# A change to a kernel

A Trainium2 kernel in Tile for eight cores. Each change is traced through the code before it is run; then its result is given, and at the end why.

## The inputs

From the reference program:

~~~python
D_MODEL = 1024
BATCH = 1
SEQ = 512
DEPTH = 1
D_MIX = D_MODEL
D_SSM = D_MIX // 2
D_FNO = D_MIX - D_SSM
SSM_GROUP = 16
N_SSM_GROUPS = D_SSM // SSM_GROUP
SSM_STATE = 64
N_FOURIER_GROUPS = 4
FOURIER_GROUP = D_FNO // N_FOURIER_GROUPS
DT_MIN = 1e-3
DT_MAX = 1e-1
PEER_HEADS = 8
PEER_NKEYS = 128
PEER_EXPERTS = PEER_NKEYS * PEER_NKEYS
PEER_TOPK = 16
PEER_QDIM = 256
PEER_HALF = PEER_QDIM // 2
PEER_BLOCK = 128
RMS_EPS = 1e-6
kernel_name = "hybrid_s5_fnet_peer_encoder_block"
~~~

The reference program's inputs, by name, type and shape, before any split over the cores:

~~~text
x: bfloat16 [1, 512, 1024]
norm1_g: bfloat16 [1, 1024]
w_in: bfloat16 [1, 1024, 1024]
ssm_a_re: bfloat16 [1, 2, 32, 64]
ssm_a_im: bfloat16 [1, 2, 32, 64]
ssm_log_step: bfloat16 [1, 2, 32]
ssm_b_re: bfloat16 [1, 2, 32, 64, 16]
ssm_b_im: bfloat16 [1, 2, 32, 64, 16]
ssm_c_re: bfloat16 [1, 2, 32, 16, 64]
ssm_c_im: bfloat16 [1, 2, 32, 16, 64]
ssm_d: bfloat16 [1, 32, 16]
w_glu: bfloat16 [1, 512, 512]
w_fourier: bfloat16 [1, 4, 128, 128]
w_out: bfloat16 [1, 1024, 1024]
norm2_g: bfloat16 [1, 1024]
w_query: bfloat16 [1, 1024, 2048]
sub_keys: bfloat16 [1, 8, 2, 128, 128]
expert_u: bfloat16 [1, 16384, 1024]
expert_v: bfloat16 [1, 16384, 1024]
final_g: bfloat16 [1024]
~~~

## The kernel

This version passes the check below. Parts that the changes do not touch are left out, as marked.

~~~python
import math
import ml_dtypes
import numpy as np
import concourse.bass as bass
from concourse import mybir
A = mybir.AluOpType
AF = mybir.ActivationFunctionType
BF = mybir.dt.bfloat16
F32 = mybir.dt.float32
U32 = mybir.dt.uint32
ET = mybir.EngineType
U16 = mybir.dt.uint16
PSUM = bass.MemoryType.PSUM
G8 = [list(range(8))]
ALL8 = ("core_a", "core_b", "hbm")
MAGIC = 12582912.0
NEG = -3.0e38
SEGS = [(0, 1, 16), (1, 1, 8), (2, 2, 5), (4, 4, 3), (8, 8, 1)]
NCAND = sum(n * m for _, n, m in SEGS)
def input_shard_spec():
    return {
        "x": (None, ALL8, None),
# ... lines 23 to 36 left out
def _consts():
# ... lines 38 to 62 left out
    bo = (n[:, None] // 4 == n[None, :] // 4) / 1024.0
    cf = bo.astype(np.float32)
    return cbf, tab, cf, kidx.astype(bf)
def kernel(tc, ins, outs):
    nc = tc.nc
    V, P, S, T = nc.vector, nc.gpsimd, nc.scalar, nc.tensor
# ... lines 69 to 75 left out
    SIZE = {BF: 2, F32: 4, U32: 4}
    def bc(ap, dim, shape):
        return ap.unsqueeze(dim).to_broadcast(shape)
    def pe_t(o, i, idn):
        T.transpose(o, i, idn)
    with (
# ... lines 82 to 84 left out
        tc.tile_pool(name="ps", bufs=2, space=PSUM) as pp,
        tc.tile_pool(name="dr", bufs=1, space=bass.MemoryType.DRAM) as dp,
        tc.manual_schedule(engines={ET.PE, ET.Activation, ET.DVE, ET.Pool}),
    ):
        def ps_tp():
            return pp.tile([128, 1024], BF, name="tp", tag="tp")
        def ps_mm():
            return pp.tile([128, 512], F32, name="mm", tag="mm")
        def ps_acc(dt=F32):
            return pp.tile([128, 512 if dt == F32 else 1024], dt, name="acc", tag="acc", bufs=4)
        def warm(n):
            w_ = pp.tile([128, 512], F32, name="wm", tag="tp")
            for _ in range(n):
                T.matmul(w_[:, 0:512], lhsT=ident, rhs=cbf[:, 0:512], start=True, stop=True)
        class Region:
            def __init__(self, off, size):
                self.off, self.end = off, off + size
                self.cur = off
            def tile(self, name, shape, dt=F32):
                n = SIZE[dt]
                for d in shape[1:]:
                    n *= d
                n = (n + 31) // 32 * 32
                assert self.cur + n <= self.end, (name, self.cur + n - self.end)
                t_ = sp.tile(shape, dt, name=name, offset=self.cur)
                self.cur += n
                return t_
            def sub(self, size):
                r = Region(self.cur, size)
                self.cur += size
                assert self.cur <= self.end
                return r
            def again(self):
                return Region(self.off, self.end - self.off)
        class Exchange:
            def __init__(self, outs_, n=1):
                self.cm = tc.collective(replica_groups=G8, shared_outs=[o[:] for o in outs_], sems=n)
                self.cc, self.outs, self.n = self.cm.__enter__(), outs_, []
            def send(self, dst, src, **kw):
                self.n.append(self.cc.remote_dma_broadcast_einops(
                    dst, src, remote_sem=self.cc.sems[len(self.n)], **kw))
            def close(self):
                for sem, n, o in zip(self.cc.sems, self.n, self.outs):
                    self.cc.wait_inc(sem, n, acquire=[o[:]])
                self.cm.__exit__(None, None, None)
        mem = Region(0, 207 * 1024 + 864)
        K = 1024
        cbf = mem.tile("cbf", [128, 820], BF)
        cf = mem.tile("cf", [128, 128])
        pm = mem.tile("pm", [128, 64])
        ck = mem.tile("ck", [128, 328], BF)
        ident = cbf[:, 0:128]
        ut_off = mem.cur
        UT = mem.tile("UT", [128, 8, 2048], BF)
        h2T = mem.tile("h2T", [128, 8, 64], BF)
        x2 = mem.tile("x2", [128, 512])
        gfin = mem.tile("gfin", [64, 256], BF)
        mhalf = mem.tile("mhalf", [128, 4])
        kiota = mem.tile("kiota", [128, 128], U32)
        rH, rV, rU, rQ, rS, rW, rG, rT, rX = (
            mem.sub(8 * K), mem.sub(32 * K), mem.sub(32 * K), mem.sub(36 * K), mem.sub(5 * K),
            mem.sub(16 * K), mem.sub(8 * K), mem.sub(8 * K), mem.sub(8 * K))
        rM = mem
        x2d = dp.tile([64, 1024], F32, name="x2d")
        bm = rH.tile("bm", [128, 4, 2, 2, 128], BF)
        h1x = [rV.tile(f"h1x{i}", [128, 8, 64, 4], BF) for i in range(2)]
        win_s = rV.tile("win_s", [128, 8, 64], BF)
        win_f = rV.tile("win_f", [128, 8, 128], BF)
        winT = rV.tile("winT", [128, 1024], BF)
        W = rV.tile("W", [128, 8, 128], BF)
        rWt = rV.sub(4 * 2304)
        wtmp = [rWt.tile(f"w{i}", [128, 4, 9, 16]) for i in range(4)]
        wc = rV.tile("wc", [128, 4, 2, 8, 16], BF)
        rVa = rV.sub(4 * K + 640)
        rVc = rQ.again()
        U = [rU.tile(f"U{i}", [128, 4, 1024], BF) for i in range(4)]
        wq = rS.tile("wq", [128, 8, 256], BF)
        sk = rS.tile("sk", [128, 2, 128], BF)
        skT = rS.tile("skT", [128, 2, 128], BF)
        wout = rW.tile("wout", [128, 8, 1024], BF)
        wglu = rG.tile("wglu", [128, 4, 512], BF)
        tab = rT.tile("tab", [128, 4, 2, 257], BF)
        mixT = rT.tile("mixT", [128, 8, 64], BF)
        rXa = rX.again()
        rXh = rX.again()
        xo64 = rXh.tile("xo64", [64, 1024], BF)
        h1n = rXh.tile("h1n", [64, 1024], BF)
        h1T = rXh.tile("h1T", [128, 2, 64, 4], BF)
        Wp = rS.again().tile("Wp", [128, 8, 4, 48], BF)
        xown = rM.tile("xown", [128, 512], BF)
        rMr = rM.sub(3 * K + 512)
        rMt = rM.sub(2 * K)
        are = rM.tile("are", [128, 4], BF)
        aim = rM.tile("aim", [128, 4], BF)
        br = rM.tile("br", [128, 2, 4, 16], BF)
        cl = rM.tile("cl", [128, 2, 2, 64], BF)
        dv = rM.tile("dv", [128, 4], BF)
        grow = [rM.tile(f"grow{i}", [8, 128], BF) for i in range(2)]
        g12 = rM.tile("g12", [128, 16], BF)
        g1, g2 = g12[:, 0:8], g12[:, 8:16]
        gf4 = rM.tile("gf4", [4, 256], BF)
        wf_raw = rM.tile("wf_raw", [128, 64], BF)
        ztab = rM.tile("ztab", [128, 2])
        lsr8 = rM.tile("lsr8", [128, 8], BF)
        nc.sync.dma_start(out=xo64[:], in_=x)
        nc.scalar.dma_start(out=lsr8[:], in_=bc(ins["ssm_log_step"][0].rearrange("d g -> (d g)"), 0, [128, 8]))
        nc.gpsimd.dma_start(out=ck[:], in_=ck_d[:])
        for eng, t_, nm in ((nc.sync, aim, "ssm_a_im"), (nc.gpsimd, are, "ssm_a_re")):
            eng.dma_start(
                out=t_[:].rearrange("p (d q) -> p d q", d=2),
                in_=ins[nm][0].rearrange("d (q g) p -> (g p) d q", g=2),
            )
        V.memset(ztab[:], 0.0)
        V.memset(dv[:], 0.0)
        S.activation(ztab[:, 1:2], ztab[:, 0:1], AF.Exp)
        nc.sync.dma_start(out=cbf[:], in_=cbf_d[:])
        nc.gpsimd.dma_start(out=grow[0][:], in_=ins["norm1_g"][0].rearrange("(a p) -> a p", p=128))
        for ri, nm in ((0, "ssm_c_re"), (1, "ssm_c_im")):
            nc.gpsimd.dma_start(out=cl[:, ri, 0, :], in_=ins[nm][0].rearrange("d g c p -> (d g c) p"))
        P.memset(mhalf[:], -0.5)
        epst = rM.tile("epst", [128, 1])
        P.memset(epst[:], 1e-6)
        pid = nc.sync.partition_id()
        w_in = ins["w_in"][0].rearrange("(a p) c -> p a c", p=128)
        gpair = nc.s_assert_within((pid >> 1) * 128 + 512, 512, 896,
                                   skip_runtime_bounds_check_because="pid < 8")
        nc.sync.dma_start(out=win_s[:], in_=w_in[:, :, bass.ds(pid * 64, 64)])
        ex0 = Exchange(h1x, 2)
        for ri, nm in ((0, "ssm_b_re"), (1, "ssm_b_im")):
            nc.sync.dma_start(
                out=br[:, ri].rearrange("p (d q) c -> p d q c", d=2),
                in_=ins[nm][0].rearrange("d (q g) p c -> (g p) d q c", g=2),
            )
        nc.sync.dma_start(out=win_f[:], in_=w_in[:, :, bass.ds(gpair, 128)])
        nc.sync.dma_start(out=wf_raw[:], in_=ins["w_fourier"][0, 0])
        for g in range(2):
            nc.sync.dma_start(out=dv[g * 64:g * 64 + 16], in_=ins["ssm_d"][0].rearrange("g c -> c g"))
        ue = ins["expert_u"][0].rearrange("(b i p) d -> b i p d", p=128, i=4)
        def after(dma, inst):
            tc.add_manual_dep(dma.ins, inst.ins.name,
                              mybir.DependencyInfo(mybir.DependencyClass.Sync, mybir.DependencyReason.DATA),
                              reason="keeps the DMA queues free for an exchange")
        def load_u(b, inst=None, i0=0, i1=4):
            for i in range(i0, i1):
                d_ = nc.sync.dma_start(out=U[b][:, i, :], in_=ue[b, i])
                if inst is not None:
                    after(d_, inst)
        def ut(n):
            tpu_ = ps_acc(BF)
            for a in range(8):
                pe_t(tpu_[:, a * 128:(a + 1) * 128], U[n // 4][:, n % 4, a * 128:(a + 1) * 128], ident)
            return lambda evac: evac(out=UT[:, :, n * 128:(n + 1) * 128],
                                     in_=tpu_[:].rearrange("p (a k) -> p a k", a=8))
        st = rM.tile("st", [128, 4, 2, 64], BF)
        V.memset(bm[:], 0.0)
        V.memset(Wp[:], 0.0)
        V.memset(st[:], 0.0)
        step = rM.tile("step", [128, 4])
        ar = rM.tile("ar", [128, 4])
        at = rM.tile("at", [128, 4])
        den = rM.tile("den", [128, 2, 4])
        tm = rM.tile("tm", [128, 4])
        ari = rM.tile("ari", [128, 2, 4])
        kix = ck[:].rearrange("p (a k) -> p a k", a=4)
        mag = rM.tile("mag", [128, 4, 20])
        junk = rMt.again().tile("junk", [64, 1024], BF)
        s1 = rM.tile("s1", [64, 2])
        r1 = rM.tile("r1", [64, 1])
        S.activation(junk[:, 0:512], xo64[:, 0:512], AF.Square, accum_out=s1[:, 0:1])
        V.scalar_tensor_tensor(out=junk[:, 512:1024], in0=xo64[:, 512:1024], scalar=1.0, in1=xo64[:, 512:1024],
                               op0=A.mult, op1=A.mult, accum_out=s1[:, 1:2])
        for g in range(2):
            S.activation(step[g * 64:g * 64 + 64, :].rearrange("p (d q) -> p d q", d=2),
                         lsr8[g * 64:g * 64 + 64].rearrange("p (d q g) -> p d q g", d=2, g=2)[:, :, :, g], AF.Exp)
        V.tensor_scalar(out=r1[:], in0=s1[:, 0:1], scalar1=s1[:, 1:2], scalar2=1.0 / 1024, op0=A.add, op1=A.mult)
        V.tensor_scalar(out=r1[:], in0=r1[:], scalar1=1e-6, scalar2=None, op0=A.add)
        V.tensor_tensor(out=ar[:], in0=are[:], in1=step[:], op=A.mult)
        V.tensor_tensor(out=mag[:], in0=bc(ar[:], 2, [128, 4, 20]), in1=kix[:, :, 0:20], op=A.mult)
        V.scalar_tensor_tensor(out=at[:], in0=aim[:], scalar=1.0 / (2 * math.pi), in1=step[:],
                               op0=A.mult, op1=A.mult)
        S.activation(mag[:], mag[:], AF.Exp)
        S.activation(ztab[:, 1:2], ztab[:, 0:1], AF.Sin)
        def trig(reg, lo_, n):
            an = reg.tile(f"an{n}", [128, 2, 4, n])
            rnd = reg.tile(f"rnd{n}", [128, 2, 4, n])
            return (
                lambda e: e.tensor_tensor(out=an[:, 0], in0=bc(at[:], 2, [128, 4, n]),
                                          in1=kix[:, :, lo_:lo_ + n], op=A.mult),
                lambda e: e.tensor_scalar(out=an[:, 1], in0=an[:, 0], scalar1=0.25, scalar2=None, op0=A.add),
                lambda e: e.tensor_scalar(out=rnd[:], in0=an[:], scalar1=MAGIC, scalar2=MAGIC, op0=A.add,
                                          op1=A.subtract),
                lambda e: e.tensor_tensor(out=an[:], in0=an[:], in1=rnd[:], op=A.subtract),
                lambda dst: S.activation(dst[:], an[:], AF.Sin, scale=6.2831845),
            )
        trs = rM.tile("trs", [128, 2, 4, 18])
        trr = rMr.tile("trr", [128, 2, 4, 64])
        ts_ = trig(rVa.again(), 0, 18)
        tr_ = trig(rVc, 18, 64)
        aord = (0, 1, 4, 5, 2, 3, 6, 7)
        tpg = ps_acc(BF)
        pe_t(tpg[:, 0:8], grow[0][:], ident[0:8, 0:8])
        P.tensor_tensor(out=r1[:], in0=r1[:], in1=mhalf[0:64, 0:1], op=A.pow)
        ts_[0](V)
        V.tensor_scalar(out=h1n[:], in0=xo64[:], scalar1=r1[:], scalar2=None, op0=A.mult)
        ts_[1](V)
        V.tensor_copy(out=g12[:, 0:8], in_=tpg[:, 0:8])
        ts_[2](V)
        ts_[3](V)
        ts_[4](trs)
        p1, p2, ws, rbc = [rXa.tile(nm, [128, 4, 2, 64]) for nm in ("p1", "p2", "ws", "rbc")]
        P.tensor_copy(out=rbc[:].rearrange("p a r n -> p a (r n)"), in_=bc(mag[:, :, 19], 2, [128, 4, 128]))
        P.memset(rbc[:, :, :, 0:1], 0.0)
        P.tensor_copy(out=Wp[:, :, :, 16:32], in_=win_s[:].rearrange("p a (x c) -> p a x c", x=4))
        tpi = [ps_tp(), ps_tp()]
        for a in aord:
            o = (a // 4 * 2 + a % 2) * 64
            pe_t(tpi[a % 4 // 2][:, o:o + 64], h1n[:, a * 128:(a + 1) * 128], ident[0:64, 0:64])
        for i in range(2):
            h1dep = V.tensor_tensor(
                out=h1T[:, i].rearrange("p t (h j) -> p h j t", h=2),
                in0=tpi[i][:, 0:256].rearrange("p (h j t) -> p h j t", h=2, j=2),
                in1=bc(g1.rearrange("p (h j) -> p h j", h=2)[:, :, 2 * i:2 * i + 2], 3, [128, 2, 2, 64]), op=A.mult)
        for i in range(2):
            ex0.send(h1x[i][:].rearrange("p r t a -> p r (t a)"), h1T[:, i].rearrange("p t a -> p (t a)"),
                     repeat="R p f -> S p R f")
        ex0.close()
        V.tensor_tensor(out=den[:, 0], in0=are[:], in1=are[:], op=A.mult)
        V.tensor_tensor(out=tm[:], in0=aim[:], in1=aim[:], op=A.mult)
        V.tensor_tensor(out=den[:, 0], in0=den[:, 0], in1=tm[:], op=A.add)
        V.reciprocal(den[:, 0], den[:, 0])
        V.tensor_tensor(out=ari[:, 0], in0=are[:], in1=den[:, 0], op=A.mult)
        V.tensor_tensor(out=ari[:, 1], in0=aim[:], in1=den[:, 0], op=A.mult)
        S.copy(out=cl[:, :, 1, :], in_=cl[:, :, 0, :])
        for dh in range(2):
            S.copy(out=xown[dh * 64:(dh + 1) * 64, :], in_=xo64[:, dh * 512:(dh + 1) * 512])
        tr_[0](P)
        tr_[1](P)
        cw_ps = ps_acc()
        cw = rM.tile("cw", [128, 128], BF)
        tpw = [ps_acc(BF), ps_acc(BF)]
        for a in range(8):
            pe_t(tpw[a // 4][:, a % 4 * 128:(a % 4 + 1) * 128], win_f[:, a, :], ident)
        for i in range(2):
            S.copy(out=winT[:, i * 512:(i + 1) * 512], in_=tpw[i][:, 0:512])
        T.matmul(cw_ps[:, 0:64], lhsT=cbf[:, 128:256], rhs=wf_raw[:], start=True, stop=True)
        T.matmul(cw_ps[:, 64:128], lhsT=cbf[:, 256:384], rhs=wf_raw[:], start=True, stop=True)
        S.copy(out=cw[:], in_=cw_ps[:, 0:128])
        tpc = ps_acc(BF)
        for ri in range(2):
            pe_t(tpc[:, ri * 128:(ri + 1) * 128], cl[:, ri].rearrange("p a b -> p (a b)"), ident)
        dgd = rM.tile("dgd", [128, 2, 16], BF)
        for g in range(2):
            d64, d16 = slice(g * 64, g * 64 + 64), slice(g * 64, g * 64 + 16)
            P.tensor_tensor(out=dgd[d64], in0=bc(ident[d64, d16], 1, [64, 2, 16]),
                            in1=bc(dv[d64].rearrange("p (q g) -> p g q", g=2)[:, g], 2, [64, 2, 16]), op=A.mult)
        after(nc.sync.dma_start(out=grow[1][:], in_=ins["norm2_g"][0].rearrange("(a p) -> a p", p=128)), h1dep)
        for i in range(4):
            after(nc.sync.dma_start(out=tab[:, i], in_=tab_d[:, i]), h1dep)
        load_u(0, h1dep, 0, 2)
        after(nc.sync.dma_start(out=wglu[:], in_=ins["w_glu"][0].rearrange("(r p) c -> p r c", p=128)), h1dep)
        after(nc.sync.dma_start(out=gf4[:], in_=ins["final_g"].rearrange("(a n) -> a n", n=256)), h1dep)
        def load_w(dst, src, r, inst):
            after(nc.sync.dma_start(out=dst[:, r:r + 2, :], in_=src.rearrange("(a p) c -> p a c", p=128)[:, r:r + 2, :]),
                  inst)
        for r2_ in (4, 6, 2):
            load_w(wout, ins["w_out"][0], r2_, h1dep)
        load_u(0, h1dep, 2, 4)
        load_u(1, h1dep, 0, 2)
        pw = rM.tile("pw", [128, 2, 4, 18])
        npw = rM.tile("npw", [128, 2, 4, 9])
        V.tensor_tensor(out=pw[:, 1], in0=mag[:, :, 0:18], in1=trs[:, 0], op=A.mult)
        V.tensor_tensor(out=pw[:, 0], in0=mag[:, :, 0:18], in1=trs[:, 1], op=A.mult)
        t1 = rM.tile("t1", [128, 4, 4])
        cc_ = rM.tile("cc_", [128, 3, 4])
        V.tensor_tensor(out=t1[:, 1], in0=pw[:, 1, :, 17], in1=ari[:, 1], op=A.mult)
        V.tensor_tensor(out=t1[:, 3], in0=pw[:, 1, :, 17], in1=ari[:, 0], op=A.mult)
        V.scalar_tensor_tensor(out=t1[:, 0], in0=pw[:, 0, :, 17], scalar=-1.0, in1=ari[:, 0], op0=A.add, op1=A.mult)
        V.scalar_tensor_tensor(out=t1[:, 2], in0=pw[:, 0, :, 17], scalar=-1.0, in1=ari[:, 1], op0=A.add, op1=A.mult)
        V.tensor_tensor(out=cc_[:, 0], in0=t1[:, 0], in1=t1[:, 1], op=A.add)
        V.tensor_tensor(out=cc_[:, 2], in0=t1[:, 3], in1=t1[:, 2], op=A.subtract)
        V.tensor_tensor(out=cc_[:, 1], in0=t1[:, 2], in1=t1[:, 3], op=A.subtract)
        bb = rM.tile("bb", [128, 2, 4, 16])
        tb = rM.tile("tb", [128, 2, 4, 16])
        V.tensor_tensor(out=bb[:], in0=br[:], in1=cc_[:, 0].unsqueeze(1).unsqueeze(3).to_broadcast([128, 2, 4, 16]),
                        op=A.mult)
        V.tensor_tensor(out=tb[:], in0=br[:, ::-1], in1=bc(cc_[:, 1:3], 3, [128, 2, 4, 16]), op=A.mult)
        S.activation(npw[:], pw[:, :, :, 0:9], AF.Copy, scale=-1.0)
        V.tensor_tensor(out=bb[:], in0=bb[:], in1=tb[:], op=A.add)
        rVb = rVa.again()
        csel = rVb.tile("csel", [128, 2, 4, 16])
# ... lines 375 to 380 left out
        def outer(eng, o, scal, mat, n):
            eng.tensor_tensor(
                out=o, in0=bc(scal, 3, [128, 4, n, 16]), in1=bc(mat, 2, [128, 4, n, 16]), op=A.mult
            )
# ... lines 385 to 389 left out
        V.tensor_tensor(out=wc[:, :, 0], in0=w1, in1=w2, op=A.subtract)
        zc = rM.tile("zc", [128, 4, 128], BF)
        uT = rM.tile("uT", [128, 2, 2, 64], BF)
        ups = ps_acc()
        def umm(i, j0, j1):
            h = h1x[i][:].rearrange("p r (t tau lo) a -> p a tau lo r t", tau=4, lo=2)
# ... lines 396 to 407 left out
        def bmt(ri, cps):
            tpp = ps_tp()
            for i in range(8):
                dq, lo = i // 2, i % 2
                for g in range(2):
                    sl = slice(g * 64, (g + 1) * 64)
                    pe_t(tpp[sl, i * 64:(i + 1) * 64],
                         wc[sl, dq, ri, lo * 4:lo * 4 + 4, :].rearrange("p t c -> p (t c)"), ident[sl, sl])
            for g in range(2):
                sl = slice(g * 64, (g + 1) * 64)
                cps[g](out=bm[sl, :, ri, :, sl], in_=tpp[sl, 0:512].rearrange("p (a l k) -> p a l k", a=4, l=2))
        bbh = rM.tile("bbh", [128, 2, 4, 16], BF)
        S.copy(out=bbh[:], in_=bb[:])
        tt_ = rMt.again().tile("tt_", [128, 2, 2, 128], BF)
        tr_[2](V)
        V.tensor_tensor(out=wc[:, :, 1], in0=w3, in1=w4, op=A.add)
# ... lines 424 to 428 left out
        clm = rVb.tile("clm", [128, 4, 2, 9, 16], BF)
        rV2 = Region(rQ.off + 8 * K, 9 * K + 256)
        v1, v2, v3, v4 = [rV2.tile(f"v{i}", [128, 4, 9, 16]) for i in range(4)]
# ... lines 432 to 437 left out
        V.tensor_tensor(out=clm[:, 0:2, 0], in0=v1[:, 0:2], in1=v2[:, 0:2], op=A.subtract)
# ... lines 439 to 443 left out
        sinr = trr[:, 0]
        w2ps = [ps_acc(), ps_acc()]
        for a in range(8):
            T.matmul(w2ps[a // 4][:, (a % 4) * 128:(a % 4 + 1) * 128], lhsT=winT[:, a * 128:(a + 1) * 128], rhs=cw[:],
                     start=True, stop=True)
        xps = ps_mm()
        for d in range(2):
            for q in range(2):
                for ri in range(2):
                    dq = 2 * d + q
                    o = xps[:, (dq * 2 + ri) * 64:(dq * 2 + ri) * 64 + 64]
                    for lo in range(2):
                        r = uT[:, q, lo, :] if d == 0 else uT[:, q, lo, ::-1]
                        T.matmul(o, lhsT=bm[:, dq, ri, lo, :], rhs=r, start=lo == 0, stop=lo == 1)
        for h in range(2):
            S.copy(out=W[:, 4 * h:4 * h + 4, :], in_=w2ps[h][:].rearrange("p (a c) -> p a c", a=4))
        S.activation(ztab[:, 1:2], ztab[:, 0:1], AF.Gelu)
        fps = ps_mm()
        def four(tau):
            fs = []
            for cs in range(2):
                fs.append(lambda cs=cs: T.matmul(
                    fps[64:128, 0:257], lhsT=zc[:, tau, cs * 64:(cs + 1) * 64], rhs=tab[:, tau, cs, :],
                    start=tau == 0 and cs == 0, stop=tau == 3 and cs == 1))
                fs.append(lambda cs=cs: T.matmul(
                    fps[0:64, 0:255], lhsT=zn[:, tau, :] if cs else zc[:, tau, 0:64],
                    rhs=tab[:, tau, cs, 255:0:-1], start=tau == 0 and cs == 0, stop=tau == 3 and cs == 1))
            return fs
        zn = rT.tile("zn", [128, 4, 64], BF)
        def zmm(h):
            zcp = ps_acc()
            for m in range(2):
                for n, a in sorted(enumerate(aord), key=lambda p: p[1]):
                    T.matmul(zcp[:, m * 128:(m + 1) * 128],
                             lhsT=h1x[n // 4][:].rearrange("p r t a -> p a (r t)")[:, n % 4, (2 * h + m) * 128:(2 * h + m + 1) * 128],
                             rhs=W[:, a, :], start=a == 0, stop=a == 7)
            def evac():
                zv = zcp[:, 0:256].rearrange("p (t c) -> p t c", t=2)
                S.copy(out=zc[:, 2 * h:2 * h + 2], in_=zv)
                S.activation(zn[:, 2 * h:2 * h + 2], zv[:, :, 64:128], AF.Copy, scale=-1.0)
            return evac
        zev0 = zmm(0)
        zev0()
        zev1 = zmm(1)
        zev1()
        kps = [ps_acc(), ps_acc()]
        for g in range(4):
            q, g2_ = g % 2, g // 2
            sl = slice(g2_ * 64, (g2_ + 1) * 64)
            def lh(d, ri):
                return bbh[sl, ri, 2 * d + q, :]
            def rh(d, ri, k0, k1):
                return clm[sl, 2 * d + q, ri, k0:k1, :].rearrange("p k c -> p (k c)")
            o = kps[g2_][0:16, q * 256:q * 256 + 240]
            for ri in range(2):
                T.matmul(o[:, 128:240], lhsT=lh(0, ri), rhs=rh(0, ri, 1, 8), start=ri == 0, stop=ri == 1)
            for ri in range(2):
                T.matmul(o[:, 0:112], lhsT=lh(1, ri), rhs=rh(1, ri, 1, 8), start=ri == 0, stop=ri == 1)
            d16 = slice(g2_ * 64, g2_ * 64 + 16)
            T.matmul(o[:, 112:128], lhsT=ident[sl, d16], rhs=dgd[sl, q, :], start=True, stop=False)
            for ri in range(2):
                T.matmul(o[:, 112:128], lhsT=lh(0, ri), rhs=rh(0, ri, 0, 1), start=False, stop=False)
                T.matmul(o[:, 112:128], lhsT=lh(1, ri), rhs=rh(1, ri, 8, 9), start=False, stop=ri == 1)
        for f in four(0) + four(1) + four(2) + four(3):
            f()
        kb = rVb.tile("kb", [16, 4, 240], BF)
        for g in range(2):
            S.copy(out=kb[:, 2 * g:2 * g + 2], in_=kps[g][0:16, :].rearrange("p (q l) -> p q l", q=2)[:, :, 0:240])
        tpg2 = ps_tp()
        pe_t(tpg2[:, 0:8], grow[1][:], ident[0:8, 0:8])
        S.copy(out=g12[:, 8:16], in_=tpg2[:, 0:8])
        rWm = rWt.again()
        ysb = rWm.tile("ysb", [64, 8, 4, 16], BF)
        mix = rWm.tile("mix", [128, 8, 64], BF)
        tps = [ps_acc(), ps_acc()]
        for lo in range(2):
            for t2 in range(2):
                for g in range(2):
                    for th_ in range(2):
                        o = g * 64 + th_ * 32
                        w0 = (7 - 4 * th_ - 2 * t2 - lo) * 16
                        T.matmul(tps[lo][o:o + 32, 0:256].rearrange("p (q k) -> p q k", q=2),
                                 lhsT=cbf[0:16, 496 - 16 * t2:528 - 16 * t2], rhs=kb[:, 2 * g:2 * g + 2, w0:w0 + 128],
                                 start=t2 == 0, stop=t2 == 1)
        for lo in range(2):
            S.copy(out=tt_[:, :, lo, :], in_=tps[lo][:, 0:256].rearrange("p (q k) -> p q k", q=2))
        xv4 = xps[:].rearrange("p (a r n) -> p a r n", a=4, r=2)
        cosb = bc(cosr, 2, [128, 4, 2, 64])
        V.tensor_tensor(out=p1[:], in0=xv4, in1=cosb, op=A.mult)
        V.tensor_tensor(out=p2[:, :, 0, :], in0=xv4[:, :, 1, :], in1=sinr, op=A.mult)
        V.scalar_tensor_tensor(out=p2[:, :, 1, :], in0=xv4[:, :, 0, :], scalar=-1.0, in1=sinr,
                               op0=A.mult, op1=A.mult)
        V.tensor_tensor(out=p1[:], in0=p1[:], in1=p2[:], op=A.add)
        V.tensor_tensor_scan(out=ws[:].rearrange("p a r n -> p (a r n)"),
                             data0=rbc[:].rearrange("p a r n -> p (a r n)"),
                             data1=p1[:].rearrange("p a r n -> p (a r n)"),
                             initial=0.0, op0=A.mult, op1=A.add)
        q1 = p1
        q2 = p2
        V.tensor_tensor(out=q1[:], in0=ws[:], in1=cosb, op=A.mult)
        V.scalar_tensor_tensor(out=q2[:, :, 0, :], in0=ws[:, :, 1, :], scalar=-1.0, in1=sinr,
                               op0=A.mult, op1=A.mult)
        P.tensor_tensor(out=q2[:, :, 1, :], in0=ws[:, :, 0, :], in1=sinr, op=A.mult)
        V.tensor_tensor(out=st[:, 0:2, :, 1:64].rearrange("p a r n -> p (a r) n"),
                        in0=q1[:, 0:2, :, 0:63].rearrange("p a r n -> p (a r) n"),
                        in1=q2[:, 0:2, :, 0:63].rearrange("p a r n -> p (a r) n"), op=A.add)
        V.tensor_tensor(out=st[:, 2:4, :, 62::-1].rearrange("p a r n -> p (a r) n"),
                        in0=q1[:, 2:4, :, 0:63].rearrange("p a r n -> p (a r) n"),
                        in1=q2[:, 2:4, :, 0:63].rearrange("p a r n -> p (a r) n"), op=A.add)
        yps = [ps_mm(), ps_acc()]
        ys, yt = [], []
        for q in range(2):
            for ri in range(2):
                for d in range(2):
                    for g in range(2):
                        gs = slice(g * 64, g * 64 + 64)
                        ys.append(lambda q=q, g=g, gs=gs, d=d, ri=ri: T.matmul(
                            yps[g][0:64, q * 128:(q + 1) * 128], lhsT=st[gs, 2 * d + q, ri, :],
                            rhs=clm[gs, 2 * d + q, ri, 1 - d:9 - d, :].rearrange("p k c -> p (k c)"),
                            start=False, stop=q == 1 and d == 1 and ri == 1))
            for lo in range(2):
                for g in range(2):
                    gs = slice(g * 64, g * 64 + 64)
                    yt.append(lambda q=q, g=g, gs=gs, lo=lo: T.matmul(
                        yps[g][0:64, q * 128:(q + 1) * 128], lhsT=uT[gs, q, lo, :], rhs=tt_[gs, q, lo, :],
                        start=q == 0 and lo == 0, stop=False))
        for f in yt + [ys[i] for q_ in (0, 2) for i in (q_, q_ + 1, q_ + 4, q_ + 5, q_ + 8, q_ + 9, q_ + 12, q_ + 13)]:
            f()
        mixf = mix[64:128].rearrange("p s t -> p (s t)")
        S.copy(out=mixf[:, 0:257], in_=fps[64:128, 0:257])
        V.tensor_copy(out=mixf[:, 257:512], in_=fps[0:64, 0:255])
        for g in range(2):
            S.activation(ysb[:].rearrange("p t (q g) c -> p q g t c", g=2)[:, :, g],
                         yps[g][0:64, 0:256].rearrange("p (q t c) -> p q t c", q=2, t=8), AF.Gelu)
        ut(0)(V.tensor_copy)
        tpy = [ps_tp(), ps_tp()]
        for t in range(8):
            pe_t(tpy[t // 4][0:64, t % 4 * 64:(t % 4 + 1) * 64], ysb[:, t].rearrange("p g c -> p (g c)"), ident[0:64, 0:64])
        mixv = mix[0:64].rearrange("p s (c t) -> p s c t", t=8)
        S.copy(out=mixv[:, :, :, 0:4], in_=tpy[0][0:64, 0:256].rearrange("p (t s c) -> p s c t", t=4, s=8))
        e1dep = V.tensor_copy(out=mixv[:, :, :, 4:8],
                               in_=tpy[1][0:64, 0:256].rearrange("p (t s c) -> p s c t", t=4, s=8))
        ex1.send(mixT[:], mix[:], rearrange="R p S f -> S p R f")
        ex1.close()
        rHa = rH.again()
        h2x = [rHa.tile(f"h2x{i}", [128, 8, 4, 64], BF) for i in range(2)]
        def h2a(a):
            return h2x[a % 4 // 2][:, :, a // 4 * 2 + a % 2, :]
        ut(1)(S.copy)
        ut(2)(V.tensor_copy)
        ut3, ut4 = ut(3), ut(4)
        P.tensor_tensor(out=pm[:], in0=ident[:, 0:64], in1=ident[:, 64:128], op=A.add)
        P.iota(kiota[:], pattern=[[1, 128]], base=0, channel_multiplier=0)
        load_w(wout, ins["w_out"][0], 0, e1dep)
        load_u(1, e1dep, 2)
        for r2_ in (0, 4):
            load_w(wq, ins["w_query"][0], r2_, e1dep)
        load_u(2, e1dep, 0, 4)
        ex2 = Exchange(h2x, 2)
        rMr2 = rMr.again()
        sg = rMr2.tile("sg", [128, 4, 64], BF)
        y2 = rMr2.tile("y2", [128, 4, 64], BF)
        f2 = rMr2.tile("f2", [128, 4, 64], BF)
        for g in range(2):
            gs = slice(g * 64, g * 64 + 64)
            V.tensor_copy(out=y2[gs], in_=mixT[0:64, g::2, :])
        for g in range(2):
            V.tensor_copy(out=f2[g * 64:g * 64 + 64], in_=mixT[64:128, g::2, :])
        ut3(V.tensor_copy)
        gps = ps_mm()
        for j in range(4):
            for r in range(4):
                T.matmul(gps[:, j * 64:(j + 1) * 64], lhsT=wglu[:, r, j * 128:(j + 1) * 128],
                         rhs=y2[:, r, :], start=r == 0, stop=r == 3)
        S.activation(sg[:].rearrange("p j t -> p (j t)"), gps[:, 0:256], AF.Tanh, scale=0.5)
        ut4(S.copy)
        S.activation(ztab[:, 1:2], ztab[:, 0:1], AF.Sqrt)
        V.tensor_scalar(out=sg[:], in0=sg[:], scalar1=0.5, scalar2=0.5, op0=A.mult, op1=A.add)
        V.tensor_tensor(out=y2[:], in0=sg[:], in1=y2[:], op=A.mult)
        ops = [ps_mm(), ps_acc()]
        NS = ((0, 256), (256, 512))
        def proj(src, c0, nh):
            for j in (2, 3, 0, 1):
                for dh in range(2):
                    a0, a1 = NS[nh]
                    T.matmul(ops[nh][dh * 64:(dh + 1) * 64, 0:a1 - a0], lhsT=src[:, j, :],
                             rhs=wout[:, c0 + j, dh * 512 + a0:dh * 512 + a1], start=c0 + j == 6, stop=c0 + j == 1)
        proj(f2, 4, 0)
        proj(f2, 4, 1)
        proj(y2, 0, 0)
        proj(y2, 0, 1)
        s2 = rM.tile("s2", [128, 2])
        jk2 = rMr2.tile("jk2", [128, 512], BF)
        evs = []
        x2b = rMr2.tile("x2b", [128, 512], BF)
        x2g = rMr.again().tile("x2g", [128, 8, 64], BF)
        h2Tv = h2T[:].rearrange("p (i h j) t -> p i h j t", i=2, h=2)
        x2gv = x2g[:].rearrange("p (i h j) t -> p i h j t", i=2, h=2)
        tph = [ps_tp(), ps_tp()]
        sps = ps_mm()
        r2 = rM.tile("r2", [128, 64])
        for nh in range(2):
            ns = slice(*NS[nh])
            V.tensor_tensor(out=x2[:, ns], in0=ops[nh][:, 0:256], in1=xown[:, ns], op=A.add)
            S.activation(jk2[:, ns], x2[:, ns], AF.Square, accum_out=s2[:, nh:nh + 1])
            V.tensor_copy(out=x2b[:, ns], in_=x2[:, ns])
        evs.append(ut(5))
        for nh in range(2):
            for j in range(2 * nh, 2 * nh + 2):
                pe_t(tph[nh][:, j % 2 * 128:(j % 2 + 1) * 128], x2b[:, j * 128:(j + 1) * 128], ident)
            T.matmul(sps[:, 0:64], lhsT=s2[:, nh:nh + 1].to_broadcast([128, 128]), rhs=pm[:],
                     start=nh == 0, stop=nh == 1)
        evs.append(ut(6))
        S.activation(r2[:], sps[:, 0:64], AF.Sqrt, bias=epst[:], scale=1.0 / 1024)
        for i in range(2):
            V.tensor_tensor(
                out=x2gv[:, i],
                in0=tph[i][:, 0:256].rearrange("p (j h t) -> p h j t", j=2, h=2),
                in1=bc(g2.rearrange("p (h j) -> p h j", h=2)[:, :, 2 * i:2 * i + 2], 3, [128, 2, 2, 64]), op=A.mult)
        gfp = ps_acc()
        T.matmul(gfp[0:64, 0:256], lhsT=cbf[0:4, 624:688], rhs=gf4[:], start=True, stop=True)
        for ev in evs:
            ev(S.copy)
        V.reciprocal(r2[:], r2[:])
        for i in range(2):
            h2dep = V.tensor_tensor(out=h2T[:, 4 * i:4 * i + 4, :], in0=x2g[:, 4 * i:4 * i + 4, :],
                                    in1=bc(r2[:], 1, [128, 4, 64]), op=A.mult)
        for i in range(2):
            ex2.send(h2x[i][:].rearrange("p r a t -> p r (a t)"), h2Tv[:, i].rearrange("p h j t -> p (h j t)"),
                     repeat="R p f -> S p R f")
        ex2.close()
        rLt = Region(rW.off, 32 * K)
        KT = rLt.tile("KT", [128, 3, 64], BF)
        exk = Exchange([KT])
        for r2_ in (2, 6):
            load_w(wq, ins["w_query"][0], r2_, h2dep)
        after(nc.sync.dma_start(out=sk[:], in_=ins["sub_keys"][0, 0].rearrange("b k d -> k b d")), h2dep)
        load_u(2, h2dep, 4)
        load_u(3, h2dep)
        after(nc.sync.dma_start(out=cf[:], in_=cf_d[:]), h2dep)
        for dh in range(2):
            after(nc.sync.dma_start(out=x2d[:, dh * 512:(dh + 1) * 512], in_=x2[dh * 64:(dh + 1) * 64, :]), h2dep)
        Vs = Region(rV.off, 32 * K).tile("Vs", [128, 16, 1024], BF)
        ve = ins["expert_v"][0].rearrange("(i p) d -> i p d", p=128)
        for i in range(16):
            after(nc.sync.dma_start(out=Vs[:, i, :], in_=ve[i]), h2dep)
        for n in range(7, 8 + 4):
            ut(n)(S.copy if n in (7, 10) else V.tensor_copy)
        S.activation(ztab[:, 1:2], ztab[:, 0:1], AF.Gelu)
        S.copy(out=gfin[:], in_=gfp[0:64, 0:256])
        qT = rX.again().tile("qT", [128, 2, 512], BF)
        qps = [ps_mm(), ps_mm()]
        for i in range(2):
            for b in range(2):
                for a in aord[4 * i:4 * i + 4]:
                    T.matmul(qps[b][:].rearrange("p (r t) -> p r t", r=8), lhsT=wq[:, a, b * 128:(b + 1) * 128],
                             rhs=h2a(a), start=a == 0, stop=a == 7)
                if i == 1 and b == 0:
                    tps_ = ps_tp()
                    for b in range(2):
                        pe_t(tps_[:, b * 128:(b + 1) * 128], sk[:, b, :], ident)
                    V.tensor_copy(out=skT[:].rearrange("p b k -> p (b k)"), in_=tps_[:, 0:256])
        V.tensor_copy(out=qT[:, 0, :], in_=qps[0][:])
        S.copy(out=qT[:, 1, :], in_=qps[1][:])
        ut(12)(S.copy)
        scp = [ps_acc(), ps_acc()]
        for m in range(4):
            for b in range(2):
                c0 = (m % 2 * 2 + b) * 128
                T.matmul(scp[m // 2][:, c0:c0 + 128], lhsT=qT[:, b, m * 128:(m + 1) * 128], rhs=skT[:, b, :],
                         start=True, stop=True)
        iot = rS.again().tile("iot", [128, 128, 16], BF)
        P.iota(iot[:], pattern=[[1, 128], [0, 16]], base=0, channel_multiplier=0,
               allow_small_or_imprecise_dtypes=True)
        rUa = rU.again()
        ga = rUa.tile("ga", [128, 16, 512], BF)
        def pre_mm(e):
            pps = ps_acc() if e in (4, 5) else ps_mm()
            for a in range(8):
                T.matmul(pps[:].rearrange("p (r t) -> p r t", r=8), lhsT=UT[:, a, e * 128:(e + 1) * 128],
                         rhs=h2a(a), start=a == 0, stop=a == 7)
            return lambda: S.activation(ga[:, e, :], pps[:], AF.Gelu)
        def pre(e):
            pre_mm(e)()
        def lt(name, shape, dt=F32):
            return rLt.tile(name, shape, dt)
        E = lt("E", [128, 8, 128])
        M = lt("M", [128, 4, 2, 16])
# ... lines 732 to 738 left out
        def top16(n, dst, src, tmp, low):
            for i in range(n):
                V.max(dst(i)[:, 0:8], src(i))
            for i in range(n):
                V.match_replace(tmp(i), dst(i)[:, 0:8], src(i), low)
            for i in range(n):
                V.max(dst(i)[:, 8:16], tmp(i))
        for g0 in (0, 4):
            top16(4, lambda i: M[:, (g0 + i) // 2, i % 2, :], lambda i: E[:, g0 + i, :],
                  lambda i: E2[:, g0 + i, :], NEG)
        iu = lt("iu", [128, 4, 16], U32)
        ju = lt("ju", [128, 4, 16], U32)
        C = lt("C", [128, 4, NCAND])
        C2 = lt("C2", [128, 4, NCAND])
        PL = lt("PL", [128, 4, NCAND], U32)
        V.tensor_scalar(out=iu[:], in0=M[:, :, 0, :].bitcast(U32), scalar1=127, scalar2=22,
                        op0=A.bitwise_and, op1=A.logical_shift_left)
        V.tensor_scalar(out=ju[:], in0=M[:, :, 1, :].bitcast(U32), scalar1=127, scalar2=15,
                        op0=A.bitwise_and, op1=A.logical_shift_left)
        V.tensor_scalar(out=iu[:], in0=iu[:], scalar1=1 << 29, scalar2=None, op0=A.bitwise_or)
# ... lines 759 to 768 left out
        TT = lt("TT", [128, 4, 16])
        top16(4, lambda i: TT[:, i, :], lambda i: C[:, i, :], lambda i: C2[:, i, :], NEG)
        cs_ = [128, 4, NCAND]
        dd = lt("dd", cs_)
# ... lines 773 to 775 left out
        V.tensor_tensor(out=dd[:], in0=C[:], in1=TT[:, :, 0:1].to_broadcast(cs_), op=A.subtract)
# ... lines 777 to 781 left out
        for e in range(3, 7):
            pre(e)
            if e < 6:
                ut(10 + e)(S.copy)
        V.tensor_tensor(out=mk[:], in0=C[:], in1=TT[:, :, 15:16].to_broadcast(cs_), op=A.is_ge)
        V.tensor_tensor(out=dn[:], in0=th[:], in1=mk[:], op=A.mult)
        Z = lt("Z", [128, 4])
        V.tensor_reduce(out=Z[:], in_=dn[:], axis=mybir.AxisListType.X, op=A.add)
        V.reciprocal(Z[:], Z[:])
        gb = lt("gb", cs_, BF)
        V.tensor_tensor(out=gb[:], in0=dn[:], in1=bc(Z[:], 2, cs_), op=A.mult)
        gu = lt("gu", cs_, U32)
        V.tensor_copy(out=gu[:], in_=gb[:].bitcast(U16))
        V.tensor_tensor(out=PL[:], in0=PL[:], in1=gu[:], op=A.bitwise_or)
        PM = lt("PM", cs_)
        V.tensor_tensor(out=PM[:], in0=PL[:].bitcast(F32), in1=mk[:], op=A.mult)
        L = lt("L", [128, 4, 16])
        top16(4, lambda i: L[:, i, :], lambda i: PM[:, i, :], lambda i: C2[:, i, :], 0.0)
        lu = lt("lu", [128, 3, 64], U32)
        Lu = L[:].bitcast(U32).rearrange("p h k -> p (h k)")
        V.tensor_scalar(out=lu[:, 0], in0=Lu, scalar1=22, scalar2=127, op0=A.logical_shift_right,
                        op1=A.bitwise_and)
        V.tensor_scalar(out=lu[:, 1], in0=Lu, scalar1=15, scalar2=127, op0=A.logical_shift_right,
                        op1=A.bitwise_and)
        V.tensor_scalar(out=lu[:, 2], in0=Lu, scalar1=0x7FFF, scalar2=None, op0=A.bitwise_and)
        lb = lt("lb", [128, 3, 64], BF)
        V.tensor_copy(out=lb[:, 0:2], in_=lu[:, 0:2])
        V.tensor_copy(out=lb[:, 2].bitcast(U16), in_=lu[:, 2])
        lbv = lb[:].rearrange("p c (m k) -> p c m k", m=4)
        KL = lt("KL", [16, 8, 3, 64], BF)
        for mp in range(2):
            tpl = ps_tp()
            for m2 in range(2):
                for c in range(3):
                    o = (m2 * 3 + c) * 128
                    pe_t(tpl[0:16, o:o + 128], lbv[:, c, mp * 2 + m2, :], ident)
            (S.copy if mp else V.tensor_copy)(
                out=KL[:, mp * 4:mp * 4 + 4].rearrange("k (m s) c t -> k m c s t", m=2),
# ... lines 820 to 826 left out
        act = rUa.tile("act", [128, 4, 16, 128], BF)
# ... lines 828 to 830 left out
        oa = rX.again().tile("oa", [128, 128, 16], BF)
        og = [Region(rX.off + 4 * K, 4 * K).tile("og0", [128, 128, 16], BF), rQa.tile("og1", [128, 128, 16], BF)]
        shp = [128, 128, 16]
        gr = [rQa.tile(f"gr{k}", [128, 8, 256], BF) for k in range(4)]
        exg = Exchange([gr[0]])
        gs_ = [rQa.tile(f"gs{k}", [128, 128, 16], BF) for k in range(4)]
        def hot(k):
            ob = ob2[k % 2]
            ts = slice(k * 16, (k + 1) * 16)
            V.tensor_tensor(out=ob[:], in0=bc(KT[:, 1, ts], 1, shp), in1=iot[:], op=A.is_equal)
            V.tensor_tensor(out=oa[:], in0=bc(KT[:, 0, ts], 1, shp), in1=iot[:], op=A.is_equal)
            V.tensor_tensor(out=og[k % 2][:], in0=oa[:], in1=bc(KT[:, 2, ts], 1, shp), op=A.mult)
        def gmm(k, half):
            ob = ob2[k % 2]
            for t4 in (half, 2 + half):
                if t4 < 2:
                    gp = ps_acc()[:].rearrange("p (t i) -> p t i", t=4)
                else:
                    gp = pp.tile([128, 4, 128], F32, name="gp", tag="tp")[:]
                for t in range(4):
                    T.matmul(gp[:, t, :], lhsT=ob[:, :, t4 * 4 + t], rhs=og[k % 2][:, :, t4 * 4 + t],
                             start=True, stop=True)
                S.copy(out=gs_[k][:, :, t4 * 4:t4 * 4 + 4], in_=gp.rearrange("p t i -> p i t"))
        def gsend(k):
            nonlocal exg
            exg.send(gr[k][:], gs_[k][:].rearrange("p (s i) t -> p s (i t)", s=8), rearrange="R p S f -> S p R f")
            exg.close()
            if k < 3:
                exg = Exchange([gr[k + 1]])
        def gate_mul(k, e4):
            es = slice(e4 * 4, e4 * 4 + 4)
            V.tensor_tensor(
                out=act[:, k, es].rearrange("p i (r t) -> p i r t", r=8),
                in0=ga[:, es].rearrange("p i (r t) -> p i r t", r=8)[:, :, :, k * 16:(k + 1) * 16],
                in1=gr[k][:].rearrange("p r (i t) -> p i r t", i=16)[:, es], op=A.mult)
        def gates(k):
            gmm(k, 0)
            gmm(k, 1)
            gsend(k)
# ... lines 870 to 888 left out
        parts = [rE.tile(f"part{k}", [128, 1024], BF) for k in range(4)]
        fo_all = [rE.tile(f"fo{k}", [64, 8, 256], BF) for k in range(4)]
        x2f = rE.tile("x2f", [64, 4, 256])
        rF = [rE.sub(1600), rE.sub(1600)]
        red = [rR.tile(f"red{k}", [64, 256], BF) for k in range(4)]
        nc.sync.dma_start(out=x2f[:], in_=x2d[:].rearrange("(k h) (a n) -> (h a) k n", h=16, n=256))
        def vmm(k, vps, e0, e1):
            for e in range(e0, e1):
                for dh in range(2):
                    T.matmul(vps[dh][:], lhsT=act[:, k, e, :],
                             rhs=Vs[:, e, dh * 512:(dh + 1) * 512], start=e == 0, stop=e == 15)
        def reduce_out(k, vps):
            part = parts[k]
            S.copy(out=part[:, 0:512], in_=vps[0][:])
            V.tensor_copy(out=part[:, 512:1024], in_=vps[1][:])
            with tc.collective(replica_groups=G8, shared_outs=[red[k][:]], shared_ins=[part[:]], sems=1) as cc:
                (sem,) = cc.sems
                n = cc.remote_dma_broadcast_einops(
                    red[k][:], part[:], remote_sem=sem, reduce="R (S h) (a n) -> S (h a) n",
                    op=A.add, sizes={"h": 16, "a": 4})
                cc.wait_inc(sem, n, acquire=[red[k][:]], acquire_for_writing=[part[:]])
        def final(k):
            sm = rF[k % 2].again()
            r3 = sm.tile(f"r3{k}", [64, 1], F32)
            fo = sm.tile(f"fo_{k}", [64, 256], BF)
            if k < 3:
                xo = sm.tile(f"xo{k}", [64, 256], F32)[:]
# ... lines 916 to 918 left out
            else:
                xo = yps_[0:64, 0:256]
                xg = sm.tile("xg", [64, 256], F32)
                S.activation(fo[:], xo, AF.Square, accum_out=s3s[k][0:64, :])
                V.tensor_tensor(out=xg[:], in0=xo, in1=gfin[:], op=A.mult)
            fps_ = ps_mm()
            T.matmul(fps_[:, 0:1], lhsT=cf[:], rhs=s3s[k][:], start=True, stop=True)
            S.activation(r3[:], fps_[0:64, 0:1], AF.Sqrt, bias=epst[0:64, :])
            V.reciprocal(r3[:], r3[:])
            if k < 3:
                V.scalar_tensor_tensor(out=fo[:], in0=xo, scalar=r3[:], in1=gfin[:], op0=A.mult, op1=A.mult)
            else:
                S.activation(fo[:, 0:128], xg[:, 0:128], AF.Copy, scale=r3[:])
                V.tensor_scalar(out=fo[:, 128:256], in0=xg[:, 128:256], scalar1=r3[:], scalar2=None, op0=A.mult)
            return fo
        def store(k):
            return nc.sync.dma_start(
                out=out.rearrange("(r k h) (a n) -> k (h a) r n", r=8, k=4, n=256)[k], in_=fo_all[k][:])
        S.activation(ztab[:, 1:2], ztab[:, 0:1], AF.Sqrt)
        s3s = [rR.tile(f"s3{k}", [128, 1], F32) for k in range(4)]
        for k in range(4):
            V.memset(s3s[k][:], 0.0)
        for k in range(3):
            vps = [ps_acc(), ps_acc()]
            vmm(k, vps, 0, 11)
            if k:
# ... lines 945 to 953 left out
        rv = [rHr.tile("rv0", [128, 768], BF), rHr.tile("rv1", [128, 256], BF)]
        ex3 = Exchange([rv[0], fo_all[2], rv[1]], 3)
        part = parts[3]
        idf = rHr.tile("idf", [64, 64])
        V.tensor_copy(out=idf[:], in_=ident[0:64, 0:64])
        vps = [ps_acc(), ps_acc(), ps_mm()]
        cols = [(0, 512), (512, 768), (768, 1024)]
        def vcol(q, e0, e1):
            c0, c1 = cols[q]
            for e in range(e0, e1):
                T.matmul(vps[q][:, 0:c1 - c0], lhsT=act[:, 3, e, :], rhs=Vs[:, e, c0:c1],
                         start=e == 0, stop=e == 15)
        def vout(q, cp):
            cp(out=part[:, cols[q][0]:cols[q][1]], in_=vps[q][:, 0:cols[q][1] - cols[q][0]])
# ... lines 968 to 982 left out
        ag = Exchange([fo_all[3][h] for h in parts_], 2)
        yps_ = ps_acc()
        T.matmul(yps_[0:64, 0:256], lhsT=idf[:], rhs=x2f[:, 3, :], start=True, stop=False)
        for a in range(4):
# ... lines 987 to 996 left out
~~~

## The check

Each version is built for the chip and then run in the instruction-level simulator with its race detector on. The run must end, and the outputs must be finite and agree with the reference within bounds. A version can fail by a data race, a semaphore race, a deadlock, NaN or inf, wrong values, a read of memory that it has not written, or a refusal by the build. The simulator fills memory that was never written with NaN and refuses most reads of bytes that still belong to an earlier tile. Tile gives a tile its slot at its first write; tiles of one tag take their slots in the order in which the code first writes them, while other ready work may be reordered; a deadlock over slots is found when the kernel is built. The race detector takes semaphore waits and drains, with what follows from them, as order. Queue order serves between TensorE's matmuls and transposes, except in the row-tile case below; on another engine it does not order a compute instruction's write after an earlier compute instruction's read, whatever the distance. It also counts as data races, when nothing orders them, two engines on one PSUM bank and 32-partition quadrant, reads included; two matmuls from different row tiles of one tiling mode into one bank and quadrant; and two Pool instructions in which different Q7 cores both read or both write the same 16 partitions, the cores being counted from each operand's start partition. A wait on an engine's compute instruction covers its earlier compute instructions. Most reads of SBUF or PSUM bytes last written under another tensor's name are refused, padding included.

## Change 1, to the kernel above

~~~diff
--- before.py
+++ after.py
@@ -230,11 +230,11 @@
                 if inst is not None:
                     after(d_, inst)
         def ut(n):
-            tpu_ = ps_acc(BF)
-            for a in range(8):
-                pe_t(tpu_[:, a * 128:(a + 1) * 128], U[n // 4][:, n % 4, a * 128:(a + 1) * 128], ident)
-            return lambda evac: evac(out=UT[:, :, n * 128:(n + 1) * 128],
-                                     in_=tpu_[:].rearrange("p (a k) -> p a k", a=8))
+            tpu_ = ps_acc(F32)
+            for a in range(4):
+                pe_t(tpu_[:, a * 128:(a + 1) * 128], U[n // 4][:, n % 4, a * 256:(a + 1) * 256].bitcast(F32), cf[:])
+            return lambda evac: evac(out=UT[:, :, n * 128:(n + 1) * 128].rearrange("p (c s) k -> p c s k", s=2),
+                                     in_=tpu_[:].bitcast(BF).rearrange("p (c k s) -> p c s k", c=4, s=2))
         st = rM.tile("st", [128, 4, 2, 64], BF)
         V.memset(bm[:], 0.0)
         V.memset(Wp[:], 0.0)
~~~

### Trace

1. The diff has one hunk, inside `ut(n)`.
   - The PSUM tile becomes `ps_acc(F32)`: [128, 512] fp32, tag "acc", bufs=4.
   - Eight bf16 transposes become four fp32 ones, over `U[...][:, n % 4, a * 256:(a + 1) * 256].bitcast(F32)`.
   - The third operand changes from `ident` (bf16, a slice of `cbf`) to `cf[:]` (fp32 [128, 128]).
   - The evacuation reads the tile as bf16 through "p (c k s) -> p c s k" and writes UT through "(c s) k -> c s k". No semaphore or tag changes.

2. Shapes and PSUM space. 256 bf16 are 128 fp32, so each input is [128, 128] and each output is `tpu_[:, a * 128:(a + 1) * 128]`. Trip a=0 covers columns 0–127, a=2 covers 256–383, and a=3 ends at 512. That is 512 × 4 = 2048 bytes, one bank, the same size as the old 1024 × 2. The slot count per `ut` stays at one "acc" tile, and the tile is still first written where the old one was. This closes on the declared shape [128, 512].

3. Is the fp32 transpose legal? The input dtype matches the output dtype and the new third operand. The Trainium skill's PSUM page says that transposes write the input dtype uncast, and the tile is fp32, so the operands agree. The slice starts at byte 512·a within a row, a multiple of 4. Closed for operand form.

4. Evacuation patterns. Viewed as bf16 the tile holds 1024 elements; "c k s" with c=4, s=2 gives k=128. The read steps are 256, 1 and 2 elements, and every element is at a multiple of 2 bytes, which is legal for a PSUM read by Vector or Scalar. The output `UT[:, :, n*128:(n+1)*128]` has 8 = 4 × 2 rows of 128. The shapes agree at [128, 4, 2, 128].

5. Who writes `cf` before the first read? The tile is made by `cf = mem.tile("cf", [128, 128])`. The only printed write is `after(nc.sync.dma_start(out=cf[:], in_=cf_d[:]), h2dep)`. It stands after `ex2.close()` and also carries a dependency on `h2dep`, the last `V.tensor_tensor` into `h2T`.
   The first use is `ut(0)(V.tensor_copy)`, placed before `ex1.send`. `ut(1)`, `ut(2)`, `ut(3)`, `ut(4)`, `ut(5)` and `ut(6)` follow, all in program order before that DMA. Only `ut(7)` onwards comes after it.
   Before the change the sole printed reader of `cf` was the matmul in `final`, far later, so the late load was sound. Now seven calls read 128 × 512 bytes that no printed line has filled. Tile derives order from accesses as written: the later DMA becomes a write after these reads, so no dependency can pull the load ahead of them. `mem` also places `cf` on its own bytes, so no other named tile fills them. The suspicion stands: a read of never-written memory.

6. What does `cf` hold when loaded? `_consts` is partly left out, but the printed lines give `bo = (n[:, None] // 4 == n[None, :] // 4) / 1024.0` and `cf = bo.astype(np.float32)`. This is a block matrix of 1/1024 in 4 × 4 blocks, not an identity. The Trainium skill's TensorE page describes the transpose as `out = in.T @ identity`, so the operand is not what that form calls for even from `ut(7)` on. Whether the mode ignores those values is not stated there.

7. Does the new UT layout suit its reader, granting perfect transposes? Fp32 column p of block c carries model columns 256c + 2p + s. The evacuation therefore puts column 256c + 2p + s at `UT[p, 2c + s, :]`. For a=0, partition 1 that is model column 2, and for a=7, partition 127 it is 1023.
   The reader `pre_mm` pairs `UT[:, a, ...]` with `h2a(a)`. That block is built from transposes of 128-column slices of `x2b`, and `wq` is loaded as "(a p) c", so `h2a(a)` holds column a·128 + p: at a=0, partition 1 that is column 1. Nothing printed permutes h2, so the contraction would pair different columns and the values would be wrong.

8. Buffer order for U. The loads of `U[b]` still precede each `ut`, and the same bytes are covered: four slices of 256 cover 0–1023. No new conflict appears.

9. Weighing. Steps 6 and 7 lead to wrong values, but they are met later in the kernel. Step 5 is met first, at `ut(0)`, and is certain on every schedule, because the only printed writer of `cf` comes after seven readers. The unwritten memory is NaN-filled, so a NaN is the nearest alternative form. The forecast is a failure by reading `cf` before it is written.

Verdict before the run: it reads memory that it has not written, or goes out of bounds (chance of passing: 2 in 100).

### Result

The version read memory that it had not written, or went out of bounds.

~~~text
concourse.bass_interp.WorkerFailure: Worker process crashed during simulation: 1 (exit code 1), 2 (exit code 1), 3 (exit code 1), 4 (exit code 1), 5 (exit code 1), 6 (exit code 1), 7 (exit code 1), 8 (exit code 1)
Worker 1 raised RuntimeError: Attempt to read data for sbuf tensor cf_105 (id: 7) accessed memory that's uninitialized
(The other workers' errors are in this exception's `raised`, and on stderr.)
~~~

## Trying a fix

Step 5 found it: the message's `cf_105` is `cf`, read by `ut(0)` before its only load. A repair can supply an fp32 identity there and, by steps 6 and 7, keep it through `ut(15)` and give `h2T`, `g2` and `wq` the column order of `UT`.

~~~diff
--- before.py
+++ after.py
@@ -180,5 +180,5 @@
         cl = rM.tile("cl", [128, 2, 2, 64], BF)
         dv = rM.tile("dv", [128, 4], BF)
-        grow = [rM.tile(f"grow{i}", [8, 128], BF) for i in range(2)]
+        grow = [rM.tile("grow0", [8, 128], BF), h2T[0:4, 0:4, :].rearrange("p a t -> p (a t)")]
         g12 = rM.tile("g12", [128, 16], BF)
         g1, g2 = g12[:, 0:8], g12[:, 8:16]
@@ -338,5 +338,5 @@
             P.tensor_tensor(out=dgd[d64], in0=bc(ident[d64, d16], 1, [64, 2, 16]),
                             in1=bc(dv[d64].rearrange("p (q g) -> p g q", g=2)[:, g], 2, [64, 2, 16]), op=A.mult)
-        after(nc.sync.dma_start(out=grow[1][:], in_=ins["norm2_g"][0].rearrange("(a p) -> a p", p=128)), h1dep)
+        after(nc.sync.dma_start(out=grow[1], in_=ins["norm2_g"][0].rearrange("(a n) -> a n", n=256)), h1dep)
         for i in range(4):
             after(nc.sync.dma_start(out=tab[:, i], in_=tab_d[:, i]), h1dep)
@@ -345,5 +345,6 @@
         after(nc.sync.dma_start(out=gf4[:], in_=ins["final_g"].rearrange("(a n) -> a n", n=256)), h1dep)
         def load_w(dst, src, r, inst):
-            after(nc.sync.dma_start(out=dst[:, r:r + 2, :], in_=src.rearrange("(a p) c -> p a c", p=128)[:, r:r + 2, :]),
+            pat = "(a p s) c -> p a s c" if dst is wq else "(a s p) c -> p a s c"
+            after(nc.sync.dma_start(out=dst[:, r:r + 2, :], in_=src.rearrange(pat, p=128, s=2)[:, r // 2]),
                   inst)
         for r2_ in (4, 6, 2):
@@ -511,6 +512,8 @@
             S.copy(out=kb[:, 2 * g:2 * g + 2], in_=kps[g][0:16, :].rearrange("p (q l) -> p q l", q=2)[:, :, 0:240])
         tpg2 = ps_tp()
-        pe_t(tpg2[:, 0:8], grow[1][:], ident[0:8, 0:8])
-        S.copy(out=g12[:, 8:16], in_=tpg2[:, 0:8])
+        for s_ in range(2):
+            pe_t(tpg2[:, s_ * 4:s_ * 4 + 4], grow[1][:, s_::2], ident[0:4, 0:4])
+        S.copy(out=g12[:, 8:16].rearrange("p (c s) -> p s c", s=2),
+               in_=tpg2[:, 0:8].rearrange("p (s c) -> p s c", s=2))
         rWm = rWt.again()
         ysb = rWm.tile("ysb", [64, 8, 4, 16], BF)
@@ -576,4 +579,5 @@
             S.activation(ysb[:].rearrange("p t (q g) c -> p q g t c", g=2)[:, :, g],
                          yps[g][0:64, 0:256].rearrange("p (q t c) -> p q t c", q=2, t=8), AF.Gelu)
+        V.tensor_copy(out=cf[:], in_=ident)
         ut(0)(V.tensor_copy)
         tpy = [ps_tp(), ps_tp()]
@@ -651,5 +655,6 @@
         for nh in range(2):
             for j in range(2 * nh, 2 * nh + 2):
-                pe_t(tph[nh][:, j % 2 * 128:(j % 2 + 1) * 128], x2b[:, j * 128:(j + 1) * 128], ident)
+                pe_t(tph[nh][:, j % 2 * 128:(j % 2 + 1) * 128],
+                     x2b[:, nh * 256 + j % 2:(nh + 1) * 256:2], ident)
             T.matmul(sps[:, 0:64], lhsT=s2[:, nh:nh + 1].to_broadcast([128, 128]), rhs=pm[:],
                      start=nh == 0, stop=nh == 1)
@@ -681,5 +686,4 @@
         load_u(2, h2dep, 4)
         load_u(3, h2dep)
-        after(nc.sync.dma_start(out=cf[:], in_=cf_d[:]), h2dep)
         for dh in range(2):
             after(nc.sync.dma_start(out=x2d[:, dh * 512:(dh + 1) * 512], in_=x2[dh * 64:(dh + 1) * 64, :]), h2dep)
@@ -784,4 +788,5 @@
             if e < 6:
                 ut(10 + e)(S.copy)
+        nc.sync.dma_start(out=cf[:], in_=cf_d[:])
         V.tensor_tensor(out=mk[:], in0=C[:], in1=TT[:, :, 15:16].to_broadcast(cs_), op=A.is_ge)
         V.tensor_tensor(out=dn[:], in0=th[:], in1=mk[:], op=A.mult)
~~~

`cf` holds the identity from `ut(0)` to `ut(15)`, and the block matrix is loaded after them for `final`. `x2b`, `norm2_g` and `wq` now put column 256c + 2p + s at block 2c + s, as `UT` does. Staging `norm2_g` in idle `h2T` bytes adds no space. Risks are the stepped transpose inputs, an fp32 transpose that does not preserve packed bits, and a left-out reader of `cf` or `grow`. Chance of passing: 77 in 100.

The patched version passed the check.

The run does not test the identity or the three column-order edits singly, and the patched version was not run on a chip. The patch cures the fault and keeps the fp32 transposes. It gives up the early load of `cf`, which now waits for the last `ut`, and adds a Vector copy. A separate fp32 identity tile, if space allows, would keep that load early.

## Why change 1 failed

The deciding rule is the check's own: a version can fail by a read of memory that it has not written. Before the change `ut` took `ident`, a slice of `cbf`, which `nc.sync.dma_start(out=cbf[:], in_=cbf_d[:])` fills near the start.

A chip would be harmed too: on silicon those transposes would take whatever bytes lay in `cf`, where the Trainium skill's TensorE page asks for an identity, and the mismatched columns would make the products wrong as well (not run).

The trace in hindsight. The forecast was right, and by the true cause; step 5 decided it. Recounted, 4 × 128 fp32 fill one 2048-byte bank, and 256·3 + 2·127 + 1 = 1023 as step 7 has it. Step 9 overstates one point: it says that step 6 leads to wrong values, where step 6 itself had left open whether the mode ignores the operand's values.

Step 6 used the printed `bo` and `cf` lines of `_consts`, though the rest of it is left out. Its doubt about the 1/1024 operand stays unsettled: the failing run stopped earlier, and the patched version puts an identity in `cf`. The mismatch of step 7 was not run alone either. The patched version keeps the new `UT` layout, matches `x2b`, `g2` and `wq` to it and passes, which shows that the layout is usable when both operands share it.

To carry over. When a change gives a constant tile a new, earlier reader, find the write that fills that tile, a load or a copy, and compare its place in the code with the first new read; check also that its contents suit the new use.
